# A change to a kernel

A Trainium2 kernel in raw Bass. Each change is traced through the code before it is run; then its result is given, and at the end why.

## The inputs

From the reference program:

~~~python
D_MODEL = 1024
BATCH = 1
SEQ = 256
DEPTH = 2
HEAD_DIM = 64
N_HEADS = D_MODEL // HEAD_DIM
N_HEADS_A = N_HEADS // 4
N_HEADS_B = N_HEADS // 4
N_HEADS_C = N_HEADS - N_HEADS_A - N_HEADS_B
WIDTH_A = N_HEADS_A * HEAD_DIM
WIDTH_B = N_HEADS_B * HEAD_DIM
WIDTH_C = N_HEADS_C * HEAD_DIM
DIFF_DIM = HEAD_DIM // 2
ROPE_THETA = 500000.0
ROPE_FRACTION = 4
Q_BLOCK = 128
MOBA_BLOCK = 256
MOBA_TOPK = 3
MOBA_Q_CHUNK = 32
DILATED_PATTERNS = ((128, 1), (512, 4), (2048, 16))
SW_BLOCK = 128
D_FF = ((8 * D_MODEL // 3 + 255) // 256) * 256
CONV_WIDTH = 3
EPS = 1e-6
NEG_INF = -1e30
DEPTH_2 = 1
SSM_WIDTH = D_MODEL // 2
SSM_GROUP = 16
SSM_GROUPS = SSM_WIDTH // SSM_GROUP
SSM_STATE = 64
DT_MIN = 1e-3
DT_MAX = 1e-1
ATTN_HEADS = 8
ATTN_KV_HEADS = 2
ATTN_WIDTH = ATTN_HEADS * HEAD_DIM
IDX_HEADS = 8
IDX_DIM = 32
TOPK_MAX = 256
ROPE_THETA_2 = 10000.0
NEG_BIG = -1e30
PEER_HEADS = 8
PEER_KEYS = 128
PEER_EXPERTS = PEER_KEYS * PEER_KEYS
PEER_KEY_DIM = 128
PEER_TOPK = 16
def setup_inputs(seed=0):
    out = dict(first_inputs(seed))
    for name, value in second_inputs(seed + 1).items():
        if name != "x":
            out[name + "_2"] = value
    return out
def setup_inputs(seed=0):
    import zlib
    import numpy as np
    out = dict(_drawn_inputs(seed))
    spreads = {}
    factors = {'a_re_2': 200.0,
     'norm_f_g_2': 22.961,
     'a_im_2': 32.4,
     'log_dt_2': 34.992,
     'b_re_2': 35.432,
     'b_im_2': 35.992,
     'c_re_2': 38.952,
     'c_im_2': 38.976}
    for name, (base, spread) in spreads.items():
        noise = np.random.default_rng([zlib.crc32(name.encode()), seed]).standard_normal(out[name].shape)
        drawn = base * np.exp(spread * noise) if base else spread * noise
        out[name] = __import__('jax').numpy.asarray(drawn.astype(out[name].dtype))
    for name, factor in factors.items():
        out[name] = (out[name] * factor).astype(out[name].dtype)
    return out
~~~

## The kernel

This version passes the check below. Parts that the changes do not touch are left out, as marked.

~~~python
import math
from contextlib import ExitStack
import numpy as np
import concourse.bass as bass
from concourse import mybir
F32 = mybir.dt.float32
F32R = mybir.dt.float32r
I32 = mybir.dt.int32
U32 = mybir.dt.uint32
BF16 = mybir.dt.bfloat16
ALU = mybir.AluOpType
ACTF = mybir.ActivationFunctionType
# ... lines 13 to 23 left out
NTILE = 22
LAM_INIT = [0.8 - 0.6 * math.exp(-0.3 * layer) for layer in range(DEPTH)]
K_ID, K_IOTA, K_MC, K_MD, K_CA, K_SA, K_CI, K_SI, K_INV, K_T = 0, 128, 256, 768, 1280, 1344, 1408, 1440, 1472, 1484
K_W = K_T + 256
# ... lines 28 to 33 left out
S_AIM = S_ARE + 16
S_W = S_AIM + 16
# ... lines 36 to 38 left out
    def up(self, *events):
        self.n += self.step
        for ev in events:
            self.values[ev] = self.n
        return self.sem
class Engine:
    def __init__(self, e, counting):
        self.e, self.counting, self.met = e, counting, {}
    def wait_ge(self, signal, *events):
        if not events:
            value = signal.n
        elif self.counting:
            value = 0
        else:
            value = max(signal.values[ev] for ev in events)
        if value > self.met.get(signal.name, 0):
            self.met[signal.name] = value
            self.e.wait_ge(signal.sem, value)
class Count:
    def then_inc(self, sem, n):
        return self
# ... lines 60 to 64 left out
    max = max_index = match_replace = op
# ... lines 66 to 72 stand in the diff
            return where.enter_context(nc.sbuf_tensor(name, [128, n], dt))
        gcol_s = scoped(ctx, "gcol", 96)
        xs = scoped(ctx, "xs", 2048)
        ids = scoped(ctx, "ids", 128)
# ... lines 77 to 85 left out
        con_s = scoped(early, "con", 1664)
# ... lines 87 to 92 left out
        mix = scoped(sc_l, "mix", 2048)[:, :].rearrange("p (t d) -> p t d", t=2)
        att = scoped(sc_l, "att", 3072)[:, :]
        headtmp = scoped(sc_l, "headtmp", 512)[:, :]
        sc_a = ExitStack()
        qkv = scoped(sc_a, "qkv", 6144)[:, :].rearrange("p (t n) -> p t n", t=2)
# ... lines 98 to 121 left out
        banks = [ctx.enter_context(nc.psum_tensor(f"bank{i}", [128, 512], F32)) for i in range(8)]
        def signal(name, step=1):
            return Signal(ctx.enter_context(nc.semaphore(name)), name, step)
# ... lines 125 to 133 stand in the diff
            first[name] = len(plan)
            plan.extend(units)
        def quarters(w, split=True):
# ... lines 137 to 146 stand in the diff
        stage(("row", "n", 2), [(rows_d[5], 1024, False)])
# ... lines 148 to 164 left out
        n_units = len(plan)
        slot = [i % 6 if i < n_early else (i - n_early) % 4 for i in range(n_units)]
        held, halves_of, before, halved = [], [], {}, {}
# ... lines 168 to 181 left out
        normed = [first["wup", L] for L in range(DEPTH)] + [first["win", 1], first["wpq"]]
# ... lines 183 to 189 stand in the diff
                lower.append("d")
# ... lines 191 to 196 left out
            elif i >= first["wpq"]:
                lower.append("dp"[i % 2])
# ... lines 199 to 206 stand in the diff
                elif first["wdown", L] + 6 <= i < first["wdown", L] + NTILE:
# ... lines 208 to 236 left out
        def con(c, n):
            return con_s[:, c - 128:c - 128 + n]
        def sml(c, n):
            return sml_s[:, c:c + n]
# ... lines 241 to 246 stand in the diff
        maskC = con(K_MC, 512).rearrange("p (t k) -> p t k", t=2)
# ... lines 248 to 250 left out
        ss, ms, rstd, rstg, sqg = stat(4), stat(2), stat(2), stat(2), stat(2)
# ... lines 252 to 254 left out
        ang, ra, rb, rn = stat(24), stat(24), stat(24), stat(24)
# ... lines 256 to 268 left out
        convs = [sml(S_CONV + 176 * L, 176).rearrange("p (n j) -> p n j", j=4) for L in range(DEPTH)]
# ... lines 270 to 275 stand in the diff
        view = [qkv[:, :, 768 * g:768 * g + 512].rearrange("p t (u d) -> p t u d", d=32 if g == DIFF else 64) for g in range(4)]
# ... lines 277 to 357 left out
        S = RT(4096).rearrange("p (t n c) -> p t n c", t=2, n=16)
# ... lines 359 to 362 left out
        pos = RT(128).bitcast(U32).rearrange("p (h k) -> p h k", h=8)
# ... lines 364 to 380 left out
        bank_of = {}
        def ps(*item):
            return banks[bank_of[item]][:, :]
# ... lines 384 to 387 left out
        def quad(bank, n=4):
# ... lines 389 to 392 left out
        OUT_STEPS = [((34, ), ()), ((), ()), ((36, ), (38, )), ((40, ), (42, )), ((44, ), (46, )), ((), ()), ((), ()), ((), ())]
# ... lines 394 to 409 left out
        def pe(p):
            emptied = [None] * 8
            turn = [0]
            def rot(of=range(8)):
                turn[0] += 1
                return list(of)[turn[0] % len(of)]
            def claim(b):
                if emptied[b]:
                    p.wait_ge(emptied[b][0], *emptied[b][1:])
            def mm(out, pairs):
# ... lines 420 to 435 left out
            def turned(st, src, ncol, ts, after, of=range(8)):
                for t in ts:
                    for k0, n in parts(st, 0, ncol // 4):
                        b = rot(of)
                        claim(b)
                        p.wait_ge(*after(t, k0 // 4))
                        for k in range(n):
                            m = p.e.transpose(banks[b][:, k * 128:k * 128 + 128], src[:, t, (k0 + k) * 128:(k0 + k + 1) * 128], ids[:, :])
# ... lines 444 to 449 stand in the diff
                        b = rot()
                        claim(b)
                        p.wait_ge(dve_out, ("nrm", st, t))
                        for k in range(4):
                            m = p.e.transpose(banks[b][:, k * 128:k * 128 + 128], src[:, t, (4 * q + k) * 128:(4 * q + k + 1) * 128], ids[:, :])
                        m.then_inc(pe_out.up(("T", st, t, q)), 1)
                        bank_of["T", st, t, q] = b
                        emptied[b] = (dve_out if q else act_out, ("hT", st, t, q))
            def by_tokens(tag, units, n_slabs, cw, nu, kper, off, ready, empties, of=range(8), skew=(), between=None, at=(0, 1), whole=hTw):
# ... lines 459 to 488 left out
            def by_features(tag, u0, n_slabs, kt, c2, off, ready, empties):
                for n in range(n_slabs):
                    i = u0 + n
                    unit(i)
                    for c in range(c2):
# ... lines 494 to 504 left out
                        m.then_inc(pe_out.up(("mm", tag, c2 * n + c), ("used", i) if c == c2 - 1 else None), 1)
# ... lines 506 to 508 left out
            def ready_tokens(st):
                return lambda t, k: p.wait_ge(dve_out, ("hT", st, t, part_of(st, k)))
            def whole_at(st, t, q):
                p.wait_ge(dve_out if q else act_out, ("hT", st, t, q))
            def ready_whole(st):
                return lambda t, k: whole_at(st, t, k // 4)
            def ready_whole_both(st):
# ... lines 516 to 521 stand in the diff
                    claim(score_bank(i))
                    ready(i)
                for i in pair:
                    nk, qT, kT = maps[i][0:3]
                    b = score_bank(i)
                    mm(banks[b][:, 0:128 * nk], [(qT, kT)]).then_inc(pe_out.up(("sc", tag, i)), 1)
# ... lines 528 to 550 left out
            def kept_streaming(n, b):
                claim(b)
# ... lines 553 to 559 stand in the diff
                    p.wait_ge(dve_out, ("qkT", L, 4 * g))
                    p.wait_ge(act_out, ("qkT", L, 4 * g + 2))
                def v_ready(i):
                    n = (1, 2, 4, 5)[maps1[i][8]]
                    p.wait_ge(dve_out, ("ev", "win", L, n, 0))
                    p.wait_ge(act_out, ("ev", "win", L, n, 1))
                def qk_turned(js, of=(0, 1)):
                    for j in js:
                        b = rot(of)
                        claim(b)
                        p.wait_ge(pool_out if j // 4 else dve_out, ("rope", L, j // 4))
# ... lines 571 to 595 left out
                def out_unit(j, halves, between=()):
                    n, h = WOUT[j]
                    i = first["wout", L] + j
                    for t in halves:
# ... lines 600 to 606 left out
                        if h == 3:
                            bank_of[("wout", L), n, t] = b
                            emptied[b] = (dve_out, ("xa", L, t, n))
                            m.then_inc(pe_out.up(("mm", ("wout", L), n, t), ("used", i) if t else None), 1)
                        elif t:
                            m.then_inc(pe_out.up(("used", i)), 1)
                        if t == 0:
# ... lines 614 to 622 stand in the diff
                        slab_banks[:] = [5, 6]
# ... lines 624 to 628 left out
                for j in range(6):
                    ahead, between = OUT_STEPS[j]
# ... lines 631 to 639 left out
                    if j == 5:
# ... lines 641 to 661 stand in the diff
                acc = [[rot() for _ in range(2)] for _ in range(2)]
                for f, t in down_order:
                    i = first["wdown", L] + f
                    if t == 0:
                        unit(i)
                    for n in range(2):
                        b = acc[t][n]
                        if f == 0:
                            claim(b)
# ... lines 671 to 676 stand in the diff
                            m.then_inc(pe_out.up(("down", L, t, n), ("used", i) if t and n else None), 1)
# ... lines 678 to 684 stand in the diff
            def input_unit(c, of):
# ... lines 686 to 692 left out
                m.then_inc(pe_out.up(("mm", "u", c), ("used", i)), 1)
# ... lines 694 to 922 left out
        def act(a):
            def load(out, src, sig, ev):
                a.e.dma_start(out, src).then_inc(sig.up(ev), 16)
            at = [0]
            def stream(i):
                stream_up_to(until[i])
            def stream_up_to(last):
                while at[0] <= last:
                    u = at[0]
                    at[0] += 1
                    if plan[u][2]:
                        a.wait_ge(slot_in[slot[u]], ("raw", u))
                        if halves_of[u] is not None:
                            a.wait_ge(pe_out, ("used", halves_of[u]))
                        a.e.activation(high_of(u), raw_of(u), ACTF.Copy).then_inc(act_hi.up(("hi", u)), 1)
            def do(out, src, f, ev, **kw):
                a.e.activation(out, src, f, **kw).then_inc(act_out.up(ev), 1)
            def squares(st, t, src, spare, n, *after):
                a.wait_ge(*after)
                do(spare, src, ACTF.Square, ("sq", st, t, n), scale=1.0 / 32, accum_out=ss[:, 2 * t + n:2 * t + n + 1])
            def half_squares(st, t, buf, n, *after):
                squares(st, t, x[:, t, 512 * n:512 * n + 512], buf[:, t, 512 * n:512 * n + 512], n, *after)
# ... lines 945 to 956 left out
            def turned(st, ts, nq):
                for t in ts:
# ... lines 959 to 964 stand in the diff
                if held_by(maps, i) is not None:
# ... lines 966 to 968 left out
            def weights_copied(tag, maps, buf, c):
                if pair_of(maps, c) and c // 2 % 2:
                    a.wait_ge(pe_out, ("eT", tag, c))
# ... lines 972 to 987 stand in the diff
                        if j // 2 % 2:
# ... lines 989 to 993 left out
                def att_step(c):
                    for i in pair_of(maps1, c):
                        exps(("a", L), maps1, att, i)
# ... lines 997 to 1006 stand in the diff
                        a.wait_ge(dve_out, "ra")
                        do(sinP, ra, ACTF.Sin, "sinP")
                        a.wait_ge(dve_out, "rb")
# ... lines 1010 to 1015 left out
                    if k == STATES[0] - 1 and L == 0:
                        a.wait_ge(sml_in, "sml")
# ... lines 1018 to 1023 left out
                for j in range(6):
# ... lines 1025 to 1027 left out
                    ahead, between = OUT_STEPS[j]
# ... lines 1029 to 1036 left out
                    if j == 5:
                        for g in OUT_TURNS[5]:
# ... lines 1039 to 1053 stand in the diff
                def y_high(f):
                    a.wait_ge(pool_out, ("ym", L, f))
# ... lines 1056 to 1060 left out
                for f in range(NTILE):
                    stream(first["wup", L] + 2 * f)
                    stream(first["wup", L] + 2 * f + 1)
                    if f >= 4:
# ... lines 1065 to 1071 stand in the diff
                            do(cb[f % 4][2], cb[f % 4][0], ACTF.Silu, ("silu", L, f))
# ... lines 1073 to 1075 left out
                for f, t in down_order:
                    if f == NTILE - 1 and L:
                        squares("g", t, x[:, t, :], hn2[:, t, :], 0, dve_out, ("xd", L, t, 1))
# ... lines 1079 to 1088 stand in the diff
                    stream(first["row", "g"])
            stream(first["row", "n", 2])
            a.wait_ge(pe_out, ("used", first["wdown", 1] + NTILE - 1))
            a.e.dma_start(ssb[:, 0:1024], wsm_d[:, 0:1024]).then_inc(wsb_in.up("wsb"), 16)
            a.e.dma_start(cw, wsm_d[:, 1024:2048]).then_inc(wsc_in.up("wsc"), 16)
            for t in range(2):
                a.wait_ge(pe_out, ("T", ("n", 2), t, 0))
                do(hTw[:, 0:4, tcols(t)], quad(ps("T", ("n", 2), t, 0)), ACTF.Copy, ("hT", ("n", 2), t, 0))
            def input_unit(c):
                a.wait_ge(pe_out, ("mm", "u", c))
# ... lines 1099 to 1110 left out
                                do(proj[:, t, n * 512:(n + 1) * 512], ps("wqkv", n, t), ACTF.Copy, ("ev", "wqkv", n, t))
# ... lines 1112 to 1115 left out
                    do(proj[:, t, 1024:1064], ps("wqk", 0, t)[:, 0:40], ACTF.Copy, ("ev", "wqk", 0, t))
# ... lines 1117 to 1124 left out
                                do(gates[:, t, n * 512:(n + 1) * 512], ps(*tag), ACTF.Sigmoid if n < 3 else ACTF.Copy, ("ev", "wga", n, t))
# ... lines 1126 to 1197 left out
                    do(S[:, t, n:n + 4, :], quad(ps("S", t, n)), ACTF.Copy, ("S", t, n))
# ... lines 1199 to 1238 left out
        def dve(v):
            at = [0]
            def stream(i):
                stream_up_to(until[i])
            def stream_up_to(last):
                while at[0] <= last:
                    u = at[0]
                    at[0] += 1
                    if plan[u][2] and lower[u] == "d":
                        v.wait_ge(act_hi, ("hi", u))
                        v.e.tensor_tensor(low_of(u), raw_of(u), high_of(u).bitcast(F32), ALU.subtract).then_inc(dve_lo.up(("lo", u)), 1)
            def tt(out, a, b, op, ev=None, alone=False):
                if not alone:
                    v.wait_ge(dve_out)
                v.e.tensor_tensor(out, a, b, op).then_inc(dve_out.up(ev), 1)
# ... lines 1254 to 1262 left out
            def copy(out, a, ev=None, alone=False):
                if not alone:
                    v.wait_ge(dve_out)
                v.e.tensor_copy(out, a).then_inc(dve_out.up(ev), 1)
# ... lines 1267 to 1272 left out
            def mean(st, t, halves=True):
                v.wait_ge(act_out, ("sq", st, t, 1 if halves else 0))
                if halves:
                    ts(ms[:, t:t + 1], ss[:, 2 * t + 1:2 * t + 2], ss[:, 2 * t:2 * t + 1], EPS, ALU.add, ALU.add, ("ms", st, t))
                else:
                    ts(ms[:, t:t + 1], ss[:, 2 * t:2 * t + 1], EPS, None, ALU.add, None, ("ms", st, t))
            def scale(st, t, buf, row):
                v.wait_ge(pool_out, ("rs", st, t))
                v.wait_ge(slot_in[slot[row]], ("raw", row))
                v.wait_ge(dve_out)
                for q in range(2):
                    half = slice(512 * q, 512 * q + 512)
                    v.e.scalar_tensor_tensor(buf[:, t, half], x[:, t, half], rstd[:, t:t + 1], raw_of(row)[:, half], ALU.mult, ALU.mult
                                             ).then_inc(dve_out.up(("nrm", st, t, q), ("used", row) if t and q else None), 1)
# ... lines 1287 to 1292 stand in the diff
                        halves_low(st, k, n, tcols(t), quad(ps("T", st, t, k), n), ("hTh", st, t, k), ("hT", st, t, k))
# ... lines 1294 to 1304 left out
            def opening():
                v.wait_ge(pos_in, "pos")
                v.wait_ge(con_in, "con")
# ... lines 1308 to 1400 left out
            def masked(tag, maps, buf, i):
                nk, mask, scale, b = maps[i][0], maps[i][4], maps[i][5], score_bank(i)
# ... lines 1403 to 1413 left out
            def to_norm(st, tag, first_u, row, buf, ev):
                def added(n, t):
                    v.wait_ge(pe_out, ("mm", tag, n, t))
                    add_to_x(n, t, ps(tag, n, t), ev + (t, n))
# ... lines 1418 to 1431 left out
                turned(st, (0,), 2, 1)
                turned(st, (1,), 2)
# ... lines 1434 to 1444 stand in the diff
                def difference(t):
# ... lines 1446 to 1493 left out
                def added(t, n):
                    v.wait_ge(pe_out, ("mm", ("wout", L), n, t))
# ... lines 1496 to 1507 stand in the diff
                    stream(first["win", L] + k)
                    if L == 0 and k in STATES:
                        next(constants_, None)
                    if k == 3:
                        v.wait_ge(act_out, "cosP", ("ev", "win", L, 0, 1))
# ... lines 1513 to 1515 left out
                for j in range(6):
# ... lines 1517 to 1519 left out
                    ahead, between = OUT_STEPS[j]
# ... lines 1521 to 1528 left out
                    if j == 5:
# ... lines 1530 to 1553 stand in the diff
                        v.wait_ge(act_out, ("c", L, f, half))
# ... lines 1555 to 1559 left out
                for f, t in down_order:
# ... lines 1561 to 1564 left out
                    if f == NTILE - 1:
# ... lines 1566 to 1568 left out
                        if L:
# ... lines 1570 to 1575 left out
                            v.wait_ge(pool_out, ("rs", "g", t))
# ... lines 1577 to 1579 left out
                            v.wait_ge(pool_out, ("rs", ("n", 2), t))
                            tt(sqg[:, t:t + 1], rstg[:, t:t + 1], rstd[:, t:t + 1], ALU.mult)
                            v.wait_ge(slot_in[slot[row2]], ("raw", row2))
                            v.wait_ge(dve_out)
# ... lines 1584 to 1594 stand in the diff
            for t in range(2):
                v.wait_ge(pe_out, ("T", ("n", 2), t, 1))
                copy(hTw[:, 4:8, tcols(t)], quad(ps("T", ("n", 2), t, 1)), ("hT", ("n", 2), t, 1), alone=True)
            krb = kr.unsqueeze(2).broadcast_to([128, 16, 32])
            kib = ki.unsqueeze(2).broadcast_to([128, 16, 32])
            v.wait_ge(wsb_in, "wsb")
# ... lines 1601 to 1606 left out
            v.wait_ge(wsc_in, "wsc")
# ... lines 1608 to 1721 left out
                    copy(S[:, t, n:n + 4, :], quad(ps("S", t, n)), ("S", t, n), alone=True)
# ... lines 1723 to 1835 left out
        def pool(g):
            at = [0]
            def stream(i):
                while at[0] <= until[i]:
                    u = at[0]
                    at[0] += 1
                    if plan[u][2] and lower[u] == "p":
                        g.wait_ge(act_hi, ("hi", u))
                        g.e.tensor_tensor(low_of(u), raw_of(u), high_of(u).bitcast(F32), ALU.subtract).then_inc(pool_lo.up(("lo", u)), 1)
            def tt(out, a, b, op, ev=None, alone=False):
                if not alone:
                    g.wait_ge(pool_out)
                g.e.tensor_tensor(out, a, b, op).then_inc(pool_out.up(ev), 1)
            def root(st, t):
                g.wait_ge(dve_out, ("ms", st, t))
                tt((rstg if st == "g" else rstd)[:, t:t + 1], ms[:, t:t + 1], neghalf[:, 0:1], ALU.pow, ("rs", st, t))
            def stream_to_norm(st, first_u, row):
# ... lines 1853 to 1856 left out
                g.wait_ge(dve_out, ("nrm", st, 1, 1))
# ... lines 1858 to 1861 left out
            def rope(u, half, cos, sin, tmp, ev):
# ... lines 1863 to 1871 left out
                tt(ts4[3], x1, sb_, ALU.mult)
# ... lines 1873 to 1882 stand in the diff
                    if c - 3 in (11, 19):
                        t = (c - 14) // 8
                        g.wait_ge(dve_out, ("ms", DIFF, L, t))
                        tt(rlam[t], rlam[t], neghalf[:, 0:4], ALU.pow, ("rs", DIFF, L, t))
# ... lines 1887 to 1892 stand in the diff
                        rope(view[ROPES[k]], 8, cosp[:, :, 4:12], sinp[:, :, 4:12], spare, ("rope", L, ROPES[k]))
                    if k == 23:
                        stream(first["win", L] + k)
                    for c in att_steps[k]:
# ... lines 1897 to 1908 stand in the diff
                for f in range(NTILE):
# ... lines 1910 to 1917 left out
                for f, t in down_order:
                    if f == NTILE - 1:
                        if L:
                            root("g", t)
# ... lines 1922 to 1932 stand in the diff
                csb = cs.unsqueeze(1).broadcast_to([128, 2, 2, 256])
# ... lines 1934 to 1938 left out
                if n == 2 * N_ROPE + 1:
                    cosI = con(K_CI, 32).rearrange("p (t f) -> p t f", t=2)
                    sinI = con(K_SI, 32).rearrange("p (t f) -> p t f", t=2)
                    g.wait_ge(act_out, ("ev", "wqk", 0, 1))
# ... lines 1943 to 1964 left out
        for engine in (pe, sp, act, dve, pool):
# ... lines 1966 to 1970 left out
        def _(e):
            sp(Engine(e, False))
        @block.scalar
        def _(e):
            act(Engine(e, False))
        @block.vector
        def _(e):
# ... lines 1978 to 1997 left out
        for dim, kc, ks in ((64, K_CA, K_SA), (32, K_CI, K_SI)):
# ... lines 1999 to 2003 left out
    for rot, o in ((8, 0), (16, 4)):
# ... lines 2005 to 2008 left out
def slabs(w, width):
    d, n = w.shape
    return w.reshape(d // 128, 128, n // width, width).transpose(2, 1, 0, 3).reshape(n // width, 128, -1)
def feat(v):
    return v.reshape(-1, 128).T
def layout(i):
# ... lines 2015 to 2027 left out
    s[:, S_LDT:S_LDT + 16] = np.repeat(np.asarray(i["log_dt_2"])[0].reshape(16, 2), 64, axis=1).T
# ... lines 2029 to 2034 stand in the diff
    rows = np.concatenate([np.arange(s, s + 256) for s in (0, 512, 768, 256)])
    a["win"] = np.stack([slabs(w_in[l][:, cols], 512) for l in range(DEPTH)])
    a["wout"] = np.stack([slabs(np.asarray(i["w_out"])[l][rows], 512) for l in range(DEPTH)])
    up = np.asarray(i["w_up"]).reshape(DEPTH, 8, 128, 2, NTILE, 128)
# ... lines 2039 to 2065 left out
    a["ut"] = u.transpose(1, 3, 2, 0).reshape(128, 128, 1024)
# ... lines 2067 to 2073 stand in the diff
    from concourse.bass_utils import run_bass_kernel_spmd as _run
    nc = _bacc.Bacc("TRN2", target_bir_lowering=False, num_devices=1, dynamic_dma_scratch_size=1024)
    made = layout(inputs)
    arrays, args = {}, []
    for name in _ORDER:
        a = np.ascontiguousarray(made[name])
        arrays[f"in_{name}_dram"] = a
        args.append(nc.dram_tensor(f"in_{name}_dram", a.shape, mybir.dt.from_np(a.dtype), kind="ExternalInput").ap())
# ... lines 2082 to 2086 left out
~~~

## The check

Each version is built for the chip and then run in the instruction-level simulator with its race detector on. The run must end, and the outputs must be finite and agree with the reference within bounds. A version can fail by a data race, a semaphore race, a deadlock, NaN or inf, wrong values, a read of memory that it has not written, or a refusal by the build. The simulator fills memory that was never written with NaN and refuses most reads of bytes that still belong to an earlier tile.

## Change 1, to the kernel above

~~~diff
--- before.py
+++ after.py
@@ -66,7 +66,7 @@
 def tcols(t):
     return slice(t * 128, (t + 1) * 128)
 ALLC = slice(0, 256)
-def program(nc, x_d, pos_d, consts_d, smalls_d, win_d, wout_d, wup_d, wdown_d, rows_d, wu_d, wqkv_d, wqk_d, wga_d, wsm_d,
+def program(nc, x_d, pos_d, consts_d, smalls_d, gcol_d, win_d, wout_d, wup_d, wdown_d, rows_d, wu_d, wqkv_d, wqk_d, wga_d, wsm_d,
             wglu_d, wsu_d, wau_d, wout2_d, wpq_d, keys_d, ut_d, vt_d, out_d, spill_d):
     with ExitStack() as ctx:
         def scoped(where, name, n, dt=F32):
@@ -125,9 +125,9 @@
         pe_out, act_out, dve_out, pool_out = [signal(n) for n in ("pe_out", "act_out", "dve_out", "pool_out")]
         act_hi, dve_lo, pool_lo = [signal(n) for n in ("act_hi", "dve_lo", "pool_lo")]
         slot_in = [signal(f"slot{i}_in", 16) for i in range(6)]
-        x0_in, x1_in, pos_in, id_in, con_in, sml_in, wsb_in, wsc_in, out_sent, spilled, back_in = [
-            signal(n, 16) for n in ("x0_in", "x1_in", "pos_in", "id_in", "con_in", "sml_in", "wsb_in", "wsc_in", "out_sent", "spilled", "back_in")]
-        signals = [pe_out, act_out, dve_out, pool_out, act_hi, dve_lo, pool_lo, x0_in, x1_in, pos_in, id_in, con_in, sml_in, wsb_in, wsc_in,
+        x0_in, x1_in, pos_in, id_in, g_in, con_in, sml_in, wsb_in, wsc_in, out_sent, spilled, back_in = [
+            signal(n, 16) for n in ("x0_in", "x1_in", "pos_in", "id_in", "g_in", "con_in", "sml_in", "wsb_in", "wsc_in", "out_sent", "spilled", "back_in")]
+        signals = [pe_out, act_out, dve_out, pool_out, act_hi, dve_lo, pool_lo, x0_in, x1_in, pos_in, id_in, g_in, con_in, sml_in, wsb_in, wsc_in,
                    out_sent, spilled, back_in] + slot_in
         plan, first = [], {}
         def stage(name, units):
@@ -137,10 +137,8 @@
             return [(w[:, h * 1024:h * 1024 + 1024], 1024, split) for h in range(w.shape[1] // 1024)]
         WOUT = [(0, 0), (0, 1), (1, 0), (1, 1), (0, 2), (1, 2), (0, 3), (1, 3)]
         for L in range(DEPTH):
-            stage(("row", "n", L), [(rows_d[L], 1024, False)])
             stage(("win", L), sum([quarters(win_d[L, n]) for n in range(6)], []))
             stage(("wout", L), [quarters(wout_d[L, n])[h] for n, h in WOUT])
-            stage(("row", "f", L), [(rows_d[2 + L], 1024, False)])
             stage(("wup", L), [(wup_d[L, f], 1024, True) for f in range(2 * NTILE)])
             stage(("wdown", L), [(wdown_d[L, f], 1024, True) for f in range(NTILE)])
         stage(("row", "g"), [(rows_d[4], 1024, False)])
@@ -183,7 +181,7 @@
         lower = []
         for i in range(n_units):
             if i < 6:
-                lower.append("pd"[i % 2])
+                lower.append("dp"[i % 2])
             elif first["ut"] <= i < first["ut"] + J_GATE:
                 lower.append("p")
             elif first["ut"] <= i < first["vt"]:
@@ -199,8 +197,8 @@
             elif i >= first["wglu"]:
                 lower.append("p")
             else:
-                L = 0 if i < first["row", "n", 1] else 1
-                if first["row", "n", L] + 7 <= i < first["wdown", L] - 5 and not (L == 0 and i < first["win", 0] + 6):
+                L = 0 if i < first["win", 1] else 1
+                if first["win", L] + 6 <= i < first["wdown", L] - 5 and not (L == 0 and i < first["win", 0] + 6):
                     lower.append("ddp"[i % 3])
                 elif first["wdown", L] <= i < first["wdown", L] + 6:
                     lower.append("p")
@@ -241,6 +239,15 @@
         def hT_of(st):
             o = 16 if st[0] == "f" else 0
             return [w[:, o:o + 2048].rearrange("p (k t) -> p k t", k=8) for w in (hh, hl)]
+        def gcol(st, k):
+            return gcol_s[:, 8 * (st[1] + 2 * (st[0] == "f")) + k:8 * (st[1] + 2 * (st[0] == "f")) + k + 1]
+        def blocks(st, t):
+            return ((0, 2), (2, 2), (4, 2), (6, 2)) if st[0] == "f" and t else ((0, 4), (4, 4))
+        def block_of(st, t, k):
+            return [(k0, n) for k0, n in blocks(st, t) if k0 <= k < k0 + n][0]
+        def turned_block(st, t, k):
+            k0 = block_of(st, t, k)[0]
+            return ps("T", st, t, k0)[:, (k - k0) * 128:(k - k0) * 128 + 128]
         def hT(st, k, cols):
             return [w[:, k, cols] for w in hT_of(st)]
         iota = con(K_IOTA, 128)
@@ -270,6 +277,7 @@
         cb = [[att[:, 768 * s + 256 * j:768 * s + 256 * j + 256] for j in range(3)] for s in range(4)]
         ta = headtmp[:, 0:256].rearrange("p (h d) -> p h d", h=4)
         tb = headtmp[:, 256:512].rearrange("p (h d) -> p h d", h=4)
+        root_rows, root_cols = headtmp[:, 0:256], headtmp[:, 256:512]
         NB = 4
         DIFF, DIL0, DIL1, CAUSAL = range(4)
         qk_cols = [768 * g + 128 * j for g in range(4) for j in range(4)]
@@ -444,6 +452,15 @@
                         m.then_inc(pe_out.up(("T", st, t, k0)), 1)
                         bank_of["T", st, t, k0] = b
                         emptied[b] = (dve_out, ("hT", st, t, k0))
+            def x_turned(st, t, k0, b, *after):
+                claim(b)
+                p.wait_ge(*after)
+                n = block_of(st, t, k0)[1]
+                for k in range(k0, k0 + n):
+                    m = p.e.transpose(banks[b][:, (k - k0) * 128:(k - k0) * 128 + 128], x[:, t, k * 128:(k + 1) * 128], ids[:, :])
+                m.then_inc(pe_out.up(("T", st, t, k0)), 1)
+                bank_of["T", st, t, k0] = b
+                emptied[b] = (dve_out, ("hT", st, t, k0 + n - 1))
             def turned_whole(st, src, ts):
                 for t in ts:
                     for q in range(2):
@@ -516,6 +533,10 @@
                 return lambda k: (whole_at(st, 0, k // 4), whole_at(st, 1, k // 4))
             def ready_both(st):
                 return lambda k: p.wait_ge(dve_out, ("hT", st, 0, part_of(st, k)), ("hT", st, 1, part_of(st, k)))
+            def ready_blocks(st):
+                return lambda k: p.wait_ge(dve_out, ("hT", st, 0, k), ("hT", st, 1, k))
+            def ready_block(st):
+                return lambda t, k: p.wait_ge(dve_out, ("hT", st, t, k))
             def scores(tag, maps, c, ready):
                 pair = pair_of(maps, c)
                 for i in pair:
@@ -553,7 +574,10 @@
                 for k in range(n):
                     p.e.transpose(banks[b][:, 128 * (k % 4):128 * (k % 4) + 128], ids[:, :], ids[:, :])
             p.wait_ge(id_in, "id")
-            turned(("n", 0), mix, 8, (0, 1), lambda t, q: (dve_out, ("nrm", ("n", 0), t, q)))
+            for q in range(2):
+                for t in range(2):
+                    x_turned(("n", 0), t, 4 * q, 2 * q + t, (x0_in, x1_in)[t], "x")
+            turn[0] += 6
             for L in range(DEPTH):
                 def qk_ready(i):
                     g = maps1[i][8]
@@ -614,9 +638,9 @@
                             for c in between:
                                 att_steps_of(c)
                 slab_banks = list(range(8))
-                slabs = by_tokens(("win", L), range(first["win", L], n_units), 6, 512, 4, 2, 0, ready_tokens(("n", L)),
-                                  lambda n, t: (act_out if t else dve_out, ("ev", "win", L, n, t)), of=slab_banks, skew=(0,),
-                                  between=(lambda: turned(("n", 1), mix, 8, (1,), lambda t, q: (dve_out, ("nrm", ("n", 1), t, q)))) if L else None, at=(3, 0))
+                slabs = by_tokens(("win", L), range(first["win", L], n_units), 6, 512, 4, 2, 0, ready_block(("n", L)),
+                                  lambda n, t: (act_out if t else dve_out, ("ev", "win", L, n, t)), of=slab_banks, skew=(0,) if L else (),
+                                  between=(lambda: [x_turned(("n", 1), 1, 4 * q, rot(), dve_out, ("xd", 0, 1, q)) for q in range(2)]) if L else None, at=(3, 0))
                 for k in range(24):
                     next(slabs)
                     if k == 7:
@@ -641,21 +665,36 @@
                         for g in OUT_TURNS[5]:
                             out_turned(g, (0, ))
                     out_unit(j, (0, 1), between)
-                for t in range(2):
-                    for j in (6, 7):
-                        out_unit(j, (t, ))
-                kept_streaming(8, 0)
-                for t, n in ((0, 22), (1, 6)):
-                    turned(("f", L), mix, 8, (t, ), lambda t, q: (dve_out, ("nrm", ("f", L), t, q)), of=(2, 3, 4, 5, 7))
-                    kept_streaming(n, 0)
+                st = ("f", L)
+                out_unit(6, (0, ))
+                out_unit(7, (0, ))
+                out_unit(6, (1, ))
+                free = ((0, 2, 3, 4, 7, 1), (0, 2, 5, 7, 6, 1))[L]
+                x_turned(st, 0, 0, free[0], dve_out, ("xa", L, 0, 0))
+                out_unit(7, (1, ))
+                x_turned(st, 1, 0, free[1], dve_out, ("xa", L, 1, 0))
+                x_turned(st, 1, 2, free[2], dve_out, ("xa", L, 1, 0))
+                x_turned(st, 0, 4, free[3], dve_out, ("xa", L, 0, 1))
+                x_turned(st, 1, 4, free[4], dve_out, ("xa", L, 1, 1))
+                x_turned(st, 1, 6, free[5], dve_out, ("xa", L, 1, 1))
+                turn[0] += 6
                 for f in range(NTILE):
+                    if f == 1:
+                        b = free[0]
+                        claim(b)
+                        p.wait_ge(dve_out, ("rb", st))
+                        for t in range(2):
+                            m = p.e.transpose(banks[b][:, tcols(t)], root_rows[:, tcols(t)], ids[:, :])
+                        m.then_inc(pe_out.up(("RT", st)), 1)
+                        bank_of["RT", st] = b
+                        emptied[b] = (dve_out, ("R", st))
                     b = rot()
                     claim(b)
                     for half in range(2):
                         i = first["wup", L] + 2 * f + half
                         unit(i)
                         m = mm3(banks[b][:, 256 * half:256 * half + 256], [unit_pair(i, k, 8, tcols(0)) for k in range(8)],
-                                [hT(("f", L), k, ALLC) for k in range(8)], True, True, ready_both(("f", L)))
+                                [hT(("f", L), k, ALLC) for k in range(8)], True, True, ready_blocks(("f", L)))
                         m.then_inc(pe_out.up(("used", i), ("up", L, f, half)), 1)
                     bank_of["up", L, f] = b
                     emptied[b] = (dve_out, ("conv", L, f, 1))
@@ -671,6 +710,10 @@
                         p.wait_ge(pool_out, ("y", L, f))
                         m = mm3(banks[b][:, :], [(yTh[:, f, tcols(t)], yTl[:, f, tcols(t)])], [unit_pair(i, 0, 1, slice(n * 512, (n + 1) * 512))],
                                 f == 0, f == NTILE - 1)
+                        if L == 0 and (f, t, n) == (NTILE - 2, 1, 0):
+                            spare = [(acc[1][1] + i) % 8 for i in (1, 2)]
+                            for q in range(2):
+                                x_turned(("n", 1), 0, 4 * q, spare[q], dve_out, ("xd", 0, 0, q))
                         if f == NTILE - 1:
                             bank_of["down", L, t, n] = b
                             emptied[b] = (dve_out, ("xd", L, t, n))
@@ -678,7 +721,7 @@
                         elif t and n:
                             m.then_inc(pe_out.up(("used", i)), 1)
                 if L == 0:
-                    turned(("n", 1), mix, 8, (0,), lambda t, q: (dve_out, ("nrm", ("n", 1), t, q)), of=[b for b in range(8) if b not in acc[1]])
+                    turn[0] += 3
             turned_whole(("n", 2), hn2, (0, ))
             kept_streaming(30, rot())
             turned_whole(("n", 2), hn2, (1, ))
@@ -959,6 +1002,11 @@
                     for k, n in parts(st, 0, nq):
                         a.wait_ge(pe_out, ("T", st, t, k))
                         do(hT_of(st)[0][:, k:k + n, tcols(t)], quad(ps("T", st, t, k), n), ACTF.Copy, ("hTh", st, t, k))
+            def x_high(st, t, ks):
+                for k in ks:
+                    a.wait_ge(pe_out, ("T", st, t, block_of(st, t, k)[0]))
+                    a.wait_ge(g_in, "g")
+                    do(hT_of(st)[0][:, k, tcols(t)], turned_block(st, t, k), ACTF.Identity, ("hTh", st, t, k), scale=gcol(st, k))
             def exps(tag, maps, buf, i):
                 nk, scale = maps[i][0], maps[i][5]
                 a.wait_ge(dve_out, ("msk", tag, i))
@@ -972,16 +1020,18 @@
                     do(*turned_pair(maps, buf, c), ACTF.Copy, ("eTc", tag, c))
             load(x[:, 0, :], x_d[:, 0, :], x0_in, "x")
             load(ids[:, :], consts_d[:, 0:128], id_in, "id")
+            load(gcol_s[:, 0:32], gcol_d, g_in, "g")
             load(pos_i, pos_d, pos_in, "pos")
             for t in range(2):
-                squares(("n", 0), t, x[:, t, :], mix[:, t, :], 0, (x0_in, x1_in)[t], "x")
-            stream_up_to(first["win", 0])
+                x_high(("n", 0), t, range(4))
+            stream_up_to(first["win", 0] + 1)
             load(con_s[:, 0:K_W - 128], consts_d[:, 128:K_W], con_in, "con")
             load(sml(0, S_W), smalls_d, sml_in, "sml")
-            turned(("n", 0), (0, ), 2)
-            stream_up_to(first["win", 0] + 1)
-            turned(("n", 0), (1, ), 2)
-            stream(0)
+            for t in range(2):
+                x_high(("n", 0), t, range(4, 8))
+            stream_up_to(first["win", 0] + 2)
+            for t in range(2):
+                squares(("n", 0), t, x[:, t, :], mix[:, t, :], 0, (x0_in, x1_in)[t], "x")
             for L in range(DEPTH):
                 def qk_turned(js):
                     for j in js:
@@ -997,10 +1047,13 @@
                     weights_copied(("a", L), maps1, att, c - 2)
                 for k in range(24):
                     if k == 0 and L:
-                        turned(("n", 1), (1,), 2)
+                        x_high(("n", 1), 1, range(8))
+                        half_squares(("n", 1), 1, mix, 0, dve_out, ("xd", 0, 1, 0))
+                        half_squares(("n", 1), 1, mix, 1, dve_out, ("xd", 0, 1, 1))
                     if k % 4 == 3:
                         a.wait_ge(pe_out, ("mm", ("win", L), k // 4, 1))
-                        do(qkv[:, 1, k // 4 * 512:k // 4 * 512 + 512], ps(("win", L), k // 4, 1), ACTF.Copy, ("ev", "win", L, k // 4, 1))
+                        a.wait_ge(pool_out, ("rs", ("n", L), 1))
+                        do(qkv[:, 1, k // 4 * 512:k // 4 * 512 + 512], ps(("win", L), k // 4, 1), ACTF.Identity, ("ev", "win", L, k // 4, 1), scale=rstd[:, 1:2])
                     qk_turned(QK_TURNS.get(k, ()))
                     stream(first["win", L] + k)
                     if k == 0 and L == 0:
@@ -1039,15 +1092,16 @@
                             out_turned(g)
                     stream(first["wout", L] + j)
                 st, ev = ("f", L), ("xa", L)
+                stream(first["wout", L] + 6)
+                x_high(st, 0, range(4))
                 half_squares(st, 0, mix, 0, dve_out, ev + (0, 0))
+                x_high(st, 1, range(4))
+                x_high(st, 0, range(4, 8))
+                x_high(st, 1, range(4, 8))
                 half_squares(st, 0, mix, 1, dve_out, ev + (0, 1))
-                stream(first["wout", L] + 6)
                 half_squares(st, 1, mix, 0, dve_out, ev + (1, 0))
                 half_squares(st, 1, mix, 1, dve_out, ev + (1, 1))
-                turned(st, (0,), 2)
                 stream(first["wout", L] + 7)
-                stream(first["row", "f", L])
-                turned(st, (1,), 2)
                 if L:
                     a.wait_ge(dve_out, ("phase", 0))
                     do(tab_half[0], tab_half[0], ACTF.Sin, ("tab", 0), scale=SIN_SCALE)
@@ -1065,7 +1119,7 @@
                         a.wait_ge(pool_out, ("y", L, f - 4))
                     for half in range(2):
                         col = convs[L][:, f + NTILE * half, :]
-                        a.wait_ge(pe_out, ("up", L, f, 1))
+                        a.wait_ge(dve_out, ("upR", L, f))
                         do(cb[f % 4][half], ps("up", L, f)[:, 256 * half:256 * half + 256], ACTF.Identity, ("c", L, f, half), scale=col[:, 2:3], bias=col[:, 3:4])
                         if half == 0:
                             a.wait_ge(dve_out, ("conv", L, f, 0))
@@ -1079,10 +1133,10 @@
                         a.wait_ge(act_out, ("sq", "g", t, 0))
                         squares("g", t, mix[:, t, :], hn2[:, t, :], 1, dve_out, ("xg", t))
                     elif f == NTILE - 1:
-                        if t:
-                            turned(("n", 1), (0,), 2)
-                        half_squares(("n", 1), t, mix, 0, dve_out, ("xd", L, t, 0))
-                        half_squares(("n", 1), t, mix, 1, dve_out, ("xd", L, t, 1))
+                        if t == 0:
+                            x_high(("n", 1), 0, range(8))
+                            half_squares(("n", 1), 0, mix, 0, dve_out, ("xd", L, 0, 0))
+                            half_squares(("n", 1), 0, mix, 1, dve_out, ("xd", L, 0, 1))
                     if t:
                         stream(first["wdown", L] + f)
                 if L:
@@ -1287,6 +1341,12 @@
             def halves_low(st, k0, n, cols, src, hi, ev):
                 v.wait_ge(act_out, hi)
                 tt(hT_of(st)[1][:, k0:k0 + n, cols], src, hT_of(st)[0][:, k0:k0 + n, cols].bitcast(F32), ALU.subtract, ev, alone=True)
+            def x_low(st, t, ks):
+                for k in ks:
+                    v.wait_ge(act_out, ("hTh", st, t, sum(block_of(st, t, k)) - 1))
+                    v.wait_ge(g_in, "g")
+                    v.e.scalar_tensor_tensor(hT_of(st)[1][:, k, tcols(t)], turned_block(st, t, k), gcol(st, k), hT_of(st)[0][:, k, tcols(t)].bitcast(F32),
+                                             ALU.mult, ALU.subtract).then_inc(dve_out.up(("hT", st, t, k)), 1)
             def turned(st, ts_, nq, q0=0):
                 for t in ts_:
                     for k, n in parts(st, q0, nq):
@@ -1434,11 +1494,13 @@
                 stream(first_u + 7)
                 stream(row)
             for t in range(2):
+                x_low(("n", 0), t, range(4))
+            stream_up_to(first["win", 0])
+            for t in range(2):
+                x_low(("n", 0), t, range(4, 8))
+            stream_up_to(first["win", 0] + 2)
+            for t in range(2):
                 mean(("n", 0), t, False)
-                scale(("n", 0), t, mix, first["row", "n", 0])
-            stream_up_to(first["win", 0])
-            turned(("n", 0), (0, 1), 2)
-            stream(0)
             opening_, constants_ = opening(), state_constants()
             for L in range(DEPTH):
                 spare = [mix[:, t, c:c + 128] for t in range(2) for c in (768, 896)]
@@ -1496,12 +1558,13 @@
                     add_to_x(n, t, ps(("wout", L), n, t), ("xa", L, t, n))
                 for k in range(24):
                     if k == 0 and L:
-                        turned(("n", 1), (1,), 2)
-                        v.wait_ge(pe_out, ("mm", ("win", L), 0, 0))
-                        copy(qkv[:, 0, 0:512], ps(("win", L), 0, 0), ("ev", "win", L, 0, 0), alone=True)
-                    elif k == 0 or k % 4 == 3 and k > 3:
+                        x_low(("n", 1), 1, range(8))
+                        mean(("n", 1), 1)
+                    if k == (0 if L else 3) or k % 4 == 3 and k > 3:
                         v.wait_ge(pe_out, ("mm", ("win", L), k // 4, 0))
-                        copy(qkv[:, 0, k // 4 * 512:k // 4 * 512 + 512], ps(("win", L), k // 4, 0), ("ev", "win", L, k // 4, 0), alone=True)
+                        v.wait_ge(pool_out, ("rs", ("n", L), 0))
+                        v.e.tensor_scalar(qkv[:, 0, k // 4 * 512:k // 4 * 512 + 512], ps(("win", L), k // 4, 0), rstd[:, 0:1], None, ALU.mult
+                                          ).then_inc(dve_out.up(("ev", "win", L, k // 4, 0)), 1)
                     if L == 0 and k in OPENING:
                         next(opening_, None)
                     qk_turned(QK_TURNS.get(k, ()))
@@ -1530,24 +1593,31 @@
                         for g in OUT_TURNS[5]:
                             out_turned(g)
                     stream(first["wout", L] + j)
-                st, row = ("f", L), first["row", "f", L]
+                st = ("f", L)
                 added(0, 0)
                 added(0, 1)
+                added(1, 0)
+                x_low(st, 0, range(4))
+                added(1, 1)
+                x_low(st, 1, range(4))
+                for k in range(4, 8):
+                    for t in range(2):
+                        x_low(st, t, (k, ))
                 stream(first["wout", L] + 6)
+                stream(first["wout", L] + 7)
                 mean(st, 0)
-                added(1, 0)
-                scale(st, 0, mix, row)
-                added(1, 1)
                 mean(st, 1)
-                turned(st, (0,), 1)
-                scale(st, 1, mix, row)
-                turned(st, (0,), 2, 1)
-                turned(st, (1,), 2)
-                stream(first["wout", L] + 7)
-                stream(row)
+                v.wait_ge(pool_out, ("rs", st, 0), ("rs", st, 1))
+                copy(root_rows.rearrange("p (a n) -> p a n", a=2), rstd[:, 0:2].unsqueeze(2).broadcast_to([128, 2, 128]), ("rb", st))
                 for f in range(NTILE):
                     stream(first["wup", L] + 2 * f)
                     stream(first["wup", L] + 2 * f + 1)
+                    if f == 0:
+                        v.wait_ge(pe_out, ("RT", st))
+                        copy(root_cols, ps("RT", st)[:, 0:256], ("R", st))
+                    both = ps("up", L, f)[:, :].rearrange("p (h t) -> p h t", h=2)
+                    v.wait_ge(pe_out, ("up", L, f, 1))
+                    tt(both, both, root_cols.unsqueeze(1).broadcast_to([128, 2, 256]), ALU.mult, ("upR", L, f))
                     for half in range(2):
                         col, c = convs[L][:, f + NTILE * half, :], cb[f % 4][half]
                         bank = ps("up", L, f)[:, 256 * half:256 * half + 256]
@@ -1584,11 +1654,10 @@
                             v.e.scalar_tensor_tensor(hn2[:, t, :], mix[:, t, :], sqg[:, t:t + 1], raw_of(row2), ALU.mult, ALU.mult
                                                      ).then_inc(dve_out.up(("nrm", ("n", 2), t), ("used", row2) if t else None), 1)
                         else:
-                            if t:
-                                turned(("n", 1), (0,), 2)
-                            mean(("n", 1), t)
-                            scale(("n", 1), t, mix, first["row", "n", 1])
-                            if t:
+                            if t == 0:
+                                x_low(("n", 1), 0, range(8))
+                                mean(("n", 1), 0)
+                            else:
                                 stream(first["wdown", L] + f)
                 if L:
                     stream(first["row", "g"])
@@ -1873,10 +1942,6 @@
                 tt(x1, ts4[0], ts4[1], ALU.subtract)
                 tt(x2, ts4[2], ts4[3], ALU.add, ev)
             g.e.memset(neghalf, -0.5).then_inc(pool_out.up("neghalf"), 1)
-            for t in range(2):
-                root(("n", 0), t)
-            g.wait_ge(dve_out, ("nrm", ("n", 0), 1, 1))
-            stream(0)
             for L in range(DEPTH):
                 spare = [mix[:, t, c:c + 128] for t in range(2) for c in (768, 896)]
                 def att_step(c):
@@ -1887,6 +1952,10 @@
                 for k in range(24):
                     if k < 23:
                         stream(first["win", L] + k)
+                    if k == 0:
+                        if L == 0:
+                            root(("n", 0), 0)
+                        root(("n", L), 1)
                     if k in ROPES and ROPES[k] != DIFF:
                         g.wait_ge(dve_out, ("ev", "win", L, k // 4, 0), ("rope", L, DIFF))
                         g.wait_ge(act_out, "cosP", ("ev", "win", L, k // 4, 1))
@@ -1897,12 +1966,10 @@
                         att_step(c)
                 for j in range(6):
                     stream(first["wout", L] + j)
+                stream(first["wout", L] + 6)
                 for t in range(2):
                     root(("f", L), t)
-                    g.wait_ge(dve_out, ("nrm", ("f", L), t, 1))
-                stream(first["wout", L] + 6)
                 stream(first["wout", L] + 7)
-                stream(first["row", "f", L])
                 def y_low(f):
                     g.wait_ge(act_out, ("yh", L, f))
                     tt(yTl[:, f, :], cb[f % 4][0], yTh[:, f, :].bitcast(F32), ALU.subtract, ("y", L, f))
@@ -1922,11 +1989,11 @@
                             root(("n", 2), t)
                             g.wait_ge(dve_out, ("nrm", ("n", 2), t))
                         else:
-                            root(("n", 1), t)
-                            g.wait_ge(dve_out, ("nrm", ("n", 1), t, 1))
+                            if t == 0:
+                                root(("n", 1), 0)
                     if t:
                         stream(first["wdown", L] + f)
-                stream(first["row", "n", 1] if L == 0 else first["row", "g"])
+                stream(first["wdown", 0] + NTILE - 1 if L == 0 else first["row", "g"])
             stream(first["row", "n", 2])
             for n in range(16):
                 cs = tab_s[:, :].rearrange("p (a n t) -> p a n t", a=2, n=16)[:, :, n, :]
@@ -2029,6 +2096,7 @@
     s[:, S_ARE:S_ARE + 16] = np.asarray(i["a_re_2"])[0].reshape(16, 128).T
     s[:, S_AIM:S_AIM + 16] = np.asarray(i["a_im_2"])[0].reshape(16, 128).T
     a["smalls"] = s
+    a["gcol"] = np.concatenate([feat(np.asarray(g)) for g in (i["g_mix"][0], i["g_mix"][1], i["g_ffn"][0], i["g_ffn"][1])], axis=1)
     w_in = np.asarray(i["w_in"])
     starts = (0, 256, 512, 1536, 2048, 2560, 1792, 2304, 2816, 768, 1024, 1280)
     cols = np.concatenate([np.arange(s, s + 256) for s in starts])
@@ -2067,7 +2135,7 @@
     v = np.asarray(i["peer_v_2"])[0].reshape(128, 128, 1024)
     a["vt"] = v.transpose(1, 0, 2)
     return a
-_ORDER = ["x", "pos", "consts", "smalls", "win", "wout", "wup", "wdown", "rows", "wu", "wqkv", "wqk", "wga", "wsm", "wglu", "wsu",
+_ORDER = ["x", "pos", "consts", "smalls", "gcol", "win", "wout", "wup", "wdown", "rows", "wu", "wqkv", "wqk", "wga", "wsm", "wglu", "wsu",
           "wau", "wout2", "wpq", "keys", "ut", "vt"]
 def kernel(**inputs):
     import concourse.bacc as _bacc
~~~

### Trace

1. Hunks in order.
- A `gcol_d` argument and a `g_in` semaphore are added.
- Row units `n` and `f` leave the plan. Lowering parity becomes `"dp"`, and bounds now start at `first["win", L]`.
- Helpers `gcol`, `blocks`, `block_of`, `turned_block` appear, and `root_rows`/`root_cols` on headtmp.
- PE: `x_turned` transposes raw x for n0, f and n1; an `RT` transpose appears at f == 1.
- ACT: `x_high` multiplies by the gain column; the t=1 evacuation of win multiplies by `rstd`.
- DVE: `x_low`; the t=0 evacuation multiplies by `rstd`; `upR` scales the up bank in place.
- Pool: roots move. The layout adds `gcol`.

2. Algebra. Normalisation is g·x·r per token. For win, tokens are output partitions, so `scale=rstd[:, 1:2]` and `rstd[:, 0:1]` are right per-partition scalars. For wup, tokens are columns. `root_rows[p, 128t+n]` is `rstd[p,t]`; transposed, every row holds r by token, and `root_cols` as [128,2,256] matches `both`. The conv and bias follow `upR`, so the scaling precedes both. The values agree.

3. Gain columns. `feat` gives [128,8]; four joined give [128,32], matching `gcol_s[:, 0:32]`. Order is mix0, mix1, ffn0, ffn1; `gcol(("f",1),7)` is 8·3+7 = 31. `_ORDER` and the signature both place gcol after smalls. Both readers wait `g_in, "g"`. Another use of `gcol_s` would stand in lines left out.

4. Can ACT and DVE read one turned bank together? `x_low` waits `("hTh", st, t, sum(block_of(st, t, k)) - 1)`. For block (0,4) that is k=3; for (2,2) also 3; for (6,2) it is 7. DVE enters only after ACT's last read of that block. The next PE claim waits `("hT", st, t, k0 + n - 1)`, DVE's last read. The Trainium skill's PSUM page makes even two concurrent readers of a bank and quadrant a collision; this chain prevents it.

5. Operand legality. `x_low` has one PSUM tensor, one SBUF tensor and a [P,1] scalar. `upR` has one PSUM input, one SBUF input and an fp32 PSUM output. The skill's VectorE limit of one PSUM tensor input holds.

6. The up bank. PE signals `("up", L, f, 1)`, DVE writes `upR`, ACT waits `("upR", L, f)`, and DVE conv waits `("c", L, f, half)`. For f=0, 10, 21 the chain is the same. Half 1 on ACT waits `("conv", L, f, 0)`, so ACT and DVE do not overlap. The `tt` without `alone` waits all `dve_out`, which covers `root_cols`.

7. Does the root transpose close a cycle? DVE at f=0 waits `("RT", st)`, issued by PE after its f=0 matmuls. PE needs wup 0 and 1 first; Pool splits both, before its f=0 wait on `("silu", L, f)`. PE then claims `free[0]`, bank 0. If f=0's `rot()` had also taken bank 0, the claim would wait `("conv", L, 0, 1)`, which follows RT on DVE, and would hang. The turn count runs through `by_tokens`, `qk_turned` and `out_turned`, partly left out. The `turn[0] += 6` lines count the direct-bank blocks, but the printed lines do not fix the phase, so this stays a risk rather than a finding.

8. `rb`. DVE waits both `("rs", st, t)`; Pool waits `("ms", st, t)`; means wait ACT's `sq`. ACT's squares wait only `xa`. Pool roots follow wout 6 streaming and precede wout 7. DVE's stream of wout 7 precedes the means and needs ACT's highs; ACT reaches its own after the squares, which need nothing from those means. No cycle is visible.

9. Tail of wout. PE runs 6 and 7 for t=0, then 6 for t=1, then `x_turned(st,0,0)` waiting `("xa", L, 0, 0)`. DVE does three adds, then `x_low(0, 0..3)`, which needs only that transpose and ACT. Then `added(1,1)` serves `x_turned(st,1,4)`. ACT asks for blocks in PE's order: (0,0), (1,0), (1,2), (0,4), (1,4), (1,6). Does an early bank, 0, belong to an open accumulation? `out_unit`'s bank choice is left out.

10. Before `out_unit(7,(0,))`, unit wout+7 must be split. In the earlier code ACT's `stream(wout 6)` stood after a wait on `("xa",0,1)`, which itself needs unit 7, so look-ahead already supplied it. ACT now streams 6 earlier. DVE streams it later, but its former place also followed `added(0, 1)`.

11. Layer 0 start. Banks 0..3 take (q,t) = 2q+t, with x0_in/x1_in and id waited. ACT high 0..3, unit streams, high 4..7, then squares; DVE lows in the same order, then the means. Pool roots at k=0 wait those means. Slab 0 is evacuated at k=3, after `("rs", ...)`; with `skew=()` nothing requires an evacuation at k=0. Early lowering alternates d, p and each engine streams its own.

12. n1, t=0. PE places `x_turned` after the mm at `(NTILE - 2, 1, 0)` and waits `("xd", 0, 0, q)`, which needs (21,0) finished. This holds only if `down_order` has (21,0) before (20,1); its definition is left out. The name itself and the separate t test show only that it is a chosen order. Banks acc[1][1]+1 and +2 are outside the four consecutive acc banks. ACT and DVE treat t=0 at (21,0) without needing later PE work beyond this transpose.

13. n1, t=1. PE turns it in `between`, at (3,0). ACT, DVE and Pool meet it at k=0. Could win unit 3 be unsplit while ACT waits? The old ACT code also waited there for T(n1,1), with one more row unit between wdown and win; dropping it brings win 3 one unit nearer. Pool now blocks at `root(("n", 1), 1)`, but after `stream(first["win", L] + k)`; `until` is left out, and no shortfall is shown.

14. Reuse of `rstd`, `ms`, `ss`, mix and headtmp. Pool's f root waits ms, behind DVE's own evacuations and ACT's squares, so both readers of the old `rstd` precede it. DVE rewrites ms only after a `rs` wait or a chain through ACT's evacuation. n1's squares in mix precede ACT's evacuation, which ropes wait for. Before layer 1 could overwrite `root_rows`, DVE has passed `("RT", st)`; `root_cols` has DVE readers only in the printed lines.

15. Weighing. The printed dependencies close. The riskiest new access is the in-place `upR` write beside ACT's read, closed by `a.wait_ge(dve_out, ("upR", L, f))`. The remaining exposure is a hang from bank 0 at f == 1 or from `down_order`, neither shown by the printed lines. The forecast is a pass, with deadlock as the leading alternative.

Verdict before the run: it passes the check (chance of passing: 70 in 100).

### Result

The version passed the check.

## Why change 1 passed

A near version failed with a data race:

~~~text
PsumBankConflict: PSUM bank conflict (core 0): DVE READ(bank4) and the earlier Activation READ(bank4) both use PSUM bank 4, partitions 0-31, and nothing orders them: the earlier instruction is Activation instruction #12 and engine DVE is only synchronized with Activation instructions through #5.
Prior Instruction I-1111 : ACT Activation out=[dt.float32r@hh_set+768:[[2304, 128], [1, 128]]] in=[dt.float32@bank4_set+384:[[512, 128], [1, 128]], 0, dt.float32@gcol_set+3:[[96, 128], [1, 1]], 0] func=ActivationFunctionType.Identity  update:S[act_out]++1
[cut]
~~~

From that version to this one (the hunks that bear on the fault; 10 others are left out):

~~~diff
--- before.py
+++ after.py
@@ -242,6 +242,11 @@
         def gcol(st, k):
             return gcol_s[:, 8 * (st[1] + 2 * (st[0] == "f")) + k:8 * (st[1] + 2 * (st[0] == "f")) + k + 1]
+        def blocks(st, t):
+            return ((0, 2), (2, 2), (4, 2), (6, 2)) if st[0] == "f" and t else ((0, 4), (4, 4))
+        def block_of(st, t, k):
+            return [(k0, n) for k0, n in blocks(st, t) if k0 <= k < k0 + n][0]
         def turned_block(st, t, k):
-            return ps("T", st, t, k // 4 * 4)[:, k % 4 * 128:k % 4 * 128 + 128]
+            k0 = block_of(st, t, k)[0]
+            return ps("T", st, t, k0)[:, (k - k0) * 128:(k - k0) * 128 + 128]
         def hT(st, k, cols):
             return [w[:, k, cols] for w in hT_of(st)]
@@ -1012,17 +1023,11 @@
             load(gcol_s[:, 0:32], gcol_d, g_in, "g")
             load(pos_i, pos_d, pos_in, "pos")
-            for k in range(2):
-                for t in range(2):
-                    x_high(("n", 0), t, (k, ))
-            stream_up_to(first["win", 0])
-            for k in range(2, 4):
-                for t in range(2):
-                    x_high(("n", 0), t, (k, ))
+            for t in range(2):
+                x_high(("n", 0), t, range(4))
             stream_up_to(first["win", 0] + 1)
             load(con_s[:, 0:K_W - 128], consts_d[:, 128:K_W], con_in, "con")
             load(sml(0, S_W), smalls_d, sml_in, "sml")
-            for k in range(4, 8):
-                for t in range(2):
-                    x_high(("n", 0), t, (k, ))
+            for t in range(2):
+                x_high(("n", 0), t, range(4, 8))
             stream_up_to(first["win", 0] + 2)
             for t in range(2):
@@ -1340,5 +1344,5 @@
             def x_low(st, t, ks):
                 for k in ks:
-                    v.wait_ge(act_out, ("hTh", st, t, k))
+                    v.wait_ge(act_out, ("hTh", st, t, sum(block_of(st, t, k)) - 1))
                     v.wait_ge(g_in, "g")
                     v.e.scalar_tensor_tensor(hT_of(st)[1][:, k, tcols(t)], turned_block(st, t, k), gcol(st, k), hT_of(st)[0][:, k, tcols(t)].bitcast(F32),
@@ -1490,11 +1494,9 @@
                 stream(first_u + 7)
                 stream(row)
-            for k in range(2):
-                for t in range(2):
-                    x_low(("n", 0), t, (k, ))
+            for t in range(2):
+                x_low(("n", 0), t, range(4))
             stream_up_to(first["win", 0])
-            for k in range(2, 8):
-                for t in range(2):
-                    x_low(("n", 0), t, (k, ))
+            for t in range(2):
+                x_low(("n", 0), t, range(4, 8))
             stream_up_to(first["win", 0] + 2)
             for t in range(2):
~~~

The easiest place to break is a PSUM bank that ACT and DVE both read: `x_high` and `x_low` each read `turned_block`, one k at a time, from a bank holding two or four transposed slices. `x_low` waits `("hTh", st, t, sum(block_of(st, t, k)) - 1)`, the block's last slice: 3 for (0,4), 3 for (2,2), 7 for (6,2). So DVE enters a bank only after ACT's last read of it, and PE's next claim waits DVE's last `hT`.

The near version waited `("hTh", st, t, k)`, covering the block only through the same slice. Its message shows ACT reading bank4 at offset 384 with gcol+3 and writing hh+768: slice k=3, t=0. In the passing version `2 * q + t` puts `("n", 0)`, t=0, q=0 in bank 0; the near version's line that chose bank 4 is not printed. DVE was synchronized with ACT only through #5, ACT's read is #12. The DVE read is cut; likely it is an `x_low` of a smaller k in that block.

The rule is in the message and the PSUM page: two engines in one bank and quadrant must be ordered, two reads included. The page reports an error status and wrong read data on trn2, so the near fault could harm a chip run; that kernel on a chip is not run.

The trace in hindsight. The forecast was right. Step 4 decided it: it named the read-with-read collision and the wait that closes it, and its 3, 3 and 7 recount correctly.

Step 7 has a false phrase: "The `turn[0] += 6` lines count the direct-bank blocks". That holds for `("f", L)`, with six `x_turned` calls, but the opening has four calls (2 q by 2 t) and also adds 6.

Steps 7, 9, 10, 12 and 13 leaned on left-out lines: the rotation phase, `out_unit`'s bank choice, `until` and `down_order`. The pass settles in the simulator that no hang arises at f == 1, at `down_order` or at win unit 3; it settles nothing about the chip.

To carry over. When a change lets two engines read slices of one PSUM bank and quadrant piece by piece, check that the second engine waits for the first engine's last access to the whole bank, not for the matching slice, unless the first engine waits for the second before its next slice, as ACT does with `("conv", L, f, 0)`.
